# A change to a kernel

A Trainium2 kernel in Tile. Each change is traced through the code before it is run; then its result is given, and at the end why.

## The inputs

From the reference program:

~~~python
D_MODEL = 1024
BATCH = 1
SEQ = 1024
DEPTH = 1
N_HEADS = 8
HEAD_DIM = 64
ATT_WIDTH = N_HEADS * HEAD_DIM
PATTERNS = ((128, 1), (512, 4), (2048, 16))
SSM_GROUPS = 16
SSM_GROUP_CH = 16
SSM_WIDTH = SSM_GROUPS * SSM_GROUP_CH
SSM_STATE = 64
D_FF = 2048
CONV_W = 3
IN_WIDTH = 3 * ATT_WIDTH + SSM_WIDTH + 2 * D_MODEL
EPS = 1e-6
NEG_INF = -1e30
kernel_name = "gated_dilated_attn_s5_hybrid_block"
_drawn_inputs = setup_inputs
def setup_inputs(seed: int = 0) -> dict:
    key = jax.random.key(seed)
    ks = jax.random.split(key, 32)
    f32 = jnp.float32
    L, D, G, N, C = DEPTH, D_MODEL, SSM_GROUPS, SSM_STATE, SSM_GROUP_CH
    nrm = lambda k, shape, sc: jax.random.normal(k, shape, f32) * sc
    inp = {}
    inp["x"] = nrm(ks[0], (BATCH, SEQ, D), 1.0)
    inp["c"] = nrm(ks[1], (BATCH, D), 1.0)
    inp["w_ada"] = nrm(ks[2], (L, D, 6 * D), 0.5 * D ** -0.5)
    inp["b_ada"] = nrm(ks[3], (L, 6 * D), 0.02)
    inp["g_mix"] = 1.0 + nrm(ks[4], (L, D), 0.02)
    inp["w_in"] = nrm(ks[5], (L, D, IN_WIDTH), D ** -0.5)
    inp["b_gate"] = nrm(ks[6], (L, 2 * D), 0.02)
    inp["a_re"] = -0.5 + nrm(ks[7], (L, G, N), 0.01)
    inp["a_im"] = jnp.pi * jnp.arange(N, dtype=f32)[None, None, :] + nrm(ks[8], (L, G, N), 0.01)
    inp["log_dt"] = jax.random.uniform(ks[9], (L, G), f32, math.log(1e-3), math.log(1e-1))
    inp["b_re"] = nrm(ks[10], (L, G, N, C), (2 * C) ** -0.5)
    inp["b_im"] = nrm(ks[11], (L, G, N, C), (2 * C) ** -0.5)
    inp["c_re"] = nrm(ks[12], (L, G, C, N), (2 * N) ** -0.5)
    inp["c_im"] = nrm(ks[13], (L, G, C, N), (2 * N) ** -0.5)
    inp["d_skip"] = nrm(ks[14], (L, SSM_WIDTH), 1.0)
    inp["w_glu"] = nrm(ks[15], (L, SSM_WIDTH, SSM_WIDTH), SSM_WIDTH ** -0.5)
    inp["b_glu"] = nrm(ks[16], (L, SSM_WIDTH), 0.02)
    inp["w_proj_att"] = nrm(ks[17], (L, ATT_WIDTH, D), ATT_WIDTH ** -0.5)
    inp["w_proj_ssm"] = nrm(ks[18], (L, SSM_WIDTH, D), SSM_WIDTH ** -0.5)
    inp["w_out"] = nrm(ks[19], (L, D, D), D ** -0.5)
    inp["g_ffn"] = 1.0 + nrm(ks[20], (L, D), 0.02)
    inp["w_up"] = nrm(ks[21], (L, D, 2 * D_FF), D ** -0.5)
    inp["w_conv"] = nrm(ks[22], (L, CONV_W, D_FF), CONV_W ** -0.5)
    inp["b_conv"] = nrm(ks[23], (L, D_FF), 0.02)
    inp["w_down"] = nrm(ks[24], (L, D_FF, D), D_FF ** -0.5)
    inp["g_final"] = 1.0 + nrm(ks[25], (D,), 0.02)
    return inp
def setup_inputs(seed=0):
    import zlib
    import numpy as np
    out = dict(_drawn_inputs(seed))
    spreads = {}
    factors = {'b_ada': 3.139,
     'g_mix': 8.0,
     'b_gate': 8.0,
     'a_re': 64.0,
     'a_im': 64.0,
     'log_dt': 64.0,
     'b_re': 64.0,
     'b_im': 64.0,
     'c_re': 64.0,
     'c_im': 64.0,
     'b_glu': 30.879,
     'g_ffn': 8.0,
     'b_conv': 23.106,
     'g_final': 7.808}
    for name, (base, spread) in spreads.items():
        noise = np.random.default_rng([zlib.crc32(name.encode()), seed]).standard_normal(out[name].shape)
        drawn = base * np.exp(spread * noise) if base else spread * noise
        out[name] = __import__('jax').numpy.asarray(drawn.astype(out[name].dtype))
    for name, factor in factors.items():
        out[name] = (out[name] * factor).astype(out[name].dtype)
    return out
~~~

## The kernel

This version passes the check below. Parts that the changes do not touch are left out, as marked.

~~~python
import math
from contextlib import ExitStack
import numpy as np
import concourse.bass as bass
import concourse.tile as tile
from concourse import mybir
from concourse.masks import make_identity
F32 = mybir.dt.float32
R32 = mybir.dt.float32r
AF = mybir.ActivationFunctionType
OP = mybir.AluOpType
PSUM = bass.MemoryType.PSUM
P = 128
D = 1024
S = 1024
KT = D // P
HF = 512
NH = 8
HD = 64
G = 16
NS = 64
C = 16
ND = KT // 2
T = 8
J = S // T
# ... lines 26 to 36 left out
U2A, U2B = 7.5, 3.0
ADA1 = 8.0
FIN = 5.0
PREP = 4
ORD0 = ("a11", "s2", "a12", "s3", "s1", "s4", "a22")
AT0 = (-7, -7, -5, -5, -3, -3, 0)
MORE = (0, 1, 2)
QLOAD = ((-7, -7, -4, -3, -1, 1, 3), (-9, -8, -4, -2, 10, 0, 15))
QHI = ((-5, -3, 0, 2, 3, 5, 6), (-7, -5, -2, 0, 12, 2, 17))
# ... lines 46 to 52 stand in the diff
S5_LAG, S5_Y = 2.0, (3.0, 8.0)
LEVEL, LEVEL_COL, LO_LAG = 0.9, 0.007, 1.4
C_BADA, C_GMIX, C_GFFN, C_GFIN, C_BGATE, C_BGLU, C_BCONV, C_WCONV = 0, 48, 56, 64, 72, 88, 90, 106
NCOL = 154
TWO_PI = 2.0 * math.pi
PI_1 = 6.28125
PI_2 = float(np.float32(np.round((TWO_PI - PI_1) * 2 ** 20) / 2 ** 20))
PI_3 = TWO_PI - PI_1 - PI_2
MAGIC = 1.5 * 2.0 ** 23
PI_IN = 3.1415925
class Weights:
    def __init__(self, b, items):
        self.b, self.items = b, items
        self.raw, self.done, self.nl, self.ns = {}, {}, 0, 0
        self.slow, self.pending, self.held, self.second = False, None, {}, 0
        self.wide = self.limit = len(items)
    def _load_to(self, n):
        b = self.b
        while self.nl < min(n, self.limit):
            ap, cols = self.items[self.nl]
            second = self.nl % 2 == 1 and self.nl >= self.second
            if self.held.get(second, -1) >= self.ns:
# ... lines 75 to 79 left out
                t = b.raw.tile([P, 1024], F32, name="wraw", tag="wraw")
            b.nc.sync.dma_start(t[:, :cols], ap)
            self.raw[self.nl] = t
            self.nl += 1
    def _split_to(self, n):
        b, nc = self.b, self.b.nc
        while self.ns < min(n, len(self.items)):
            self.finish()
            self._load_to(self.ns + 1)
            cols = self.items[self.ns][1]
            raw = self.raw.pop(self.ns)
            if self.ns >= self.small and ((self.ns - self.small) % 3 == 0 or self.wide + 2 <= self.ns < self.wide + 4 or
                                          self.ns >= len(self.items) - 2):
                w = b.A([P, 2, 1024], R32, "whA")
            else:
                w = b.whl.tile([P, 2, 1024], R32, name="whl", tag="whl")
# ... lines 96 to 98 left out
            self.pending = self._parts(w, raw, cols, lo, 256 if self.slow else cols, self.ns)
            b.spawn(self.pending)
    def _parts(self, w, raw, cols, lo, step, n):
        nc = self.b.nc
        for c in range(0, cols, step):
            cs = slice(c, c + step)
            nc.scalar.activation(w[:, 0, cs], raw[:, cs], AF.Copy)
            if step == cols:
                yield LO_LAG
            lo.tensor_sub(w[:, 1, cs], raw[:, cs], w[:, 0, cs].bitcast(F32))
            if c + step == cols:
                self._load_to(n + 2)
            yield 0.8
    def finish(self):
        if self.pending is not None:
            self.b.drain(self.pending)
            for _ in self.pending:
                pass
            self.pending = None
    def get(self, i):
        self._split_to(i + 1)
        if self.ns == i + 1:
            self.finish()
        return self.done.pop(i)
    def prefetch(self, n):
        self._split_to(n)
class Builder:
    def __init__(self, tc, I, O):
        self.tc, self.nc, self.I, self.O = tc, tc.nc, I, O
        self.clock = 0.0
        self.bg = []
    def unit(self, us):
        self.clock += us
        for t in list(self.bg):
            while t in self.bg and t[1] <= self.clock:
                try:
                    t[1] = self.clock + next(t[0])
                except StopIteration:
                    self.bg.remove(t)
    def spawn(self, gen, delay=0.0):
        self.bg.append([gen, self.clock + delay])
    def drain(self, *gens):
        for t in list(self.bg):
            if not gens or t[0] in gens:
                for _ in t[0]:
                    pass
                self.bg.remove(t)
        if self.bg and not gens:
            self.drain()
    def ps(self, tag):
        return self.psum.tile([P, HF], F32, name="ps_" + tag, tag=tag, bufs={"mm": 2, "s": 2, "t": 2, "o": 2}[tag])
    def A(self, shape, dt, name="pgA"):
        return self.pgA.tile(shape, dt, name=name, tag="A")
    def B(self, shape, dt, name="pgB"):
        return self.pgB.tile(shape, dt, name=name, tag="B")
    def tp(self, dt=F32, shape=None):
        return self.tpp.tile(shape or [P, HF], dt, name="tp", tag="tp")
    def mm3(self, ps, wh, wl, xh, xl, first, last):
        nc = self.nc
        nc.tensor.matmul(ps, wh, xh, start=first, stop=False)
        nc.tensor.matmul(ps, wh, xl, start=False, stop=False)
        nc.tensor.matmul(ps, wl, xh, start=False, stop=last)
    def group(self, ps, w, kt, X, hf, c0=0):
# ... lines 162 to 166 left out
    def part(self, ps, w, x, cs):
        for k in range(KT // 2):
            xh, xl = x(k)
            ws = slice(k * P, (k + 1) * P)
            self.mm3(ps, w[:, 0, ws], w[:, 1, ws], xh[:, cs], xl[:, cs], k == 0, k == KT // 2 - 1)
            self.unit(0.65 * (cs.stop - cs.start) / HF)
    def run(self, gen):
        for us in gen:
            self.unit(us)
def body(tc, I, O, dbg=None):
    b = Builder(tc, I, O)
    nc = tc.nc
    with ExitStack() as ctx:
        ctx.enter_context(tc.manual_schedule())
        cst = ctx.enter_context(tc.tile_pool(name="cst", bufs=1))
        b.whl = ctx.enter_context(tc.tile_pool(name="whl", bufs=2))
        b.pgA = ctx.enter_context(tc.tile_pool(name="pgA", bufs=17))
        b.pgB = ctx.enter_context(tc.tile_pool(name="pgB", bufs=6))
        b.raw = ctx.enter_context(tc.tile_pool(name="raw", bufs=1))
        b.psum = ctx.enter_context(tc.tile_pool(name="psum", bufs=1, space=PSUM))
# ... lines 187 to 189 left out
        cols = cst.tile([P, NCOL], F32, name="cols")
        nc.sync.dma_start(cols, I["cols"])
        b.cols = cols
        pk = ExitStack()
        pkl = pk.enter_context(tc.tile_pool(name="pkl", bufs=1))
        KL = [pkl.tile([P, 2, S], R32, name=f"KL{i}") for i in range(2)]
# ... lines 196 to 199 left out
        pg1 = p1.enter_context(tc.tile_pool(name="pg1", bufs=1))
        b.tpp = p1.enter_context(tc.tile_pool(name="tp1", bufs=3))
        xs = [b.B([P, S], F32, "xk") if k < 6 else pg1.tile([P, S], F32, name=f"x{k}") for k in range(KT)]
        spar = cst.tile([P, 3, G], F32, name="spar")
        items = []
        for p in range(1, 4):
            items += [(I["wq"][p], 1024), (I["wk"][p], 1024)]
        items += [(I["wus"][1], 1024)]
        i_att = len(items) + 5
        att_order = "g0 g1 g2 p0 p1 p2 g3 p3 g4 p4 g5 p5 g6 p6 g7 p7".split()
        for it in att_order:
            m = int(it[1])
            items += [(I["wga"][m], 1024) if it[0] == "g" else (I["wpa"][m], 512)]
        i_mrg = len(items)
        merge_order = "g0 g1 g2 g3 glu g4 p0 g5 p2 g6 p4 g7 p6".split()
        for it in merge_order:
            items += [(I["wglu"], 512) if it == "glu" else (I["wgs"][int(it[1])], 1024) if it[0] == "g" else
                      (I["wps"][int(it[1]) // 2], 512)]
        i_out = len(items)
        items += [(I["wout"][m], 1024) for _ in range(2) for m in range(KT)]
        i_up = len(items)
        items += [(I["wup"][j], 1024) for j in (0, FT // 2, FT, FT + FT // 2)]
        W = Weights(b, items)
        W.wide, W.small, W.vec = i_up, i_out, i_mrg + 4
        W.second = i_att
        ident = cst.tile([P, P], F32, name="ident")
        make_identity(nc, ident)
        b.nones = cst.tile([P, P], F32, name="nones")
        nc.vector.memset(b.nones, -1.0)
        b.epsc = cst.tile([P, 1], F32, name="epsc")
        nc.vector.memset(b.epsc, EPS)
        mod = cst.tile([P, 48], F32, name="mod")
        gs1 = cst.tile([P, KT], F32, name="gs1")
        gs2 = cst.tile([P, KT], F32, name="gs2")
        mcol = cst.tile([P, 16, 4], F32, name="mcol")
# ... lines 235 to 237 left out
        for _ in range(WARM):
            nc.tensor.matmul(wps[:, :P], b.nones, b.nones, start=True, stop=True)
        halves = [slice(0, HF), slice(HF, S)]
        rr = pg1.tile([P, S], F32, name="rr")
        rows, raws = {}, {}
        def load_row(j):
            if j % 2 == 0:
                page = b.A([P, 2, D], F32, "ada")
                rows[j], rows[j + 1] = page[:, 0], page[:, 1]
            nc.sync.dma_start(rows[j], I["wada"][j * P:(j + 1) * P])
        def load_w(i):
            t = b.raw.tile([P, 1024], F32, name="wraw", tag="wraw") if i % 2 else \
                pg1.tile([P, 1024], F32, name="wvx", tag="wvx")
            src = I["w0"][i] if i < 4 else I["wv"][i - 4]
            for cs in halves if i == 0 else [slice(0, 1024)]:
                nc.sync.dma_start(t[:, cs], src[:, cs])
# ... lines 254 to 260 stand in the diff
        def split_hi(i):
            raw = raws.pop(i)
            w = b.whl.tile([P, 2, 1024], R32, name="whl", tag="whl") if i == 1 else b.A([P, 2, 1024], R32, "whA")
            nc.scalar.activation(w[:, 0], raw, AF.Copy)
            return w, lambda: nc.vector.tensor_sub(w[:, 1], raw, w[:, 0].bitcast(F32))
        def xg_hi(k, parts):
            if k not in xg:
                xg[k] = b.A([P, 2, S], R32, "xg")
            for hs in parts:
                nc.scalar.activation(xg[k][:, 0, hs], xs[k][:, hs], AF.Copy, scale=gs1[:, k:k + 1])
        def row_dot(j):
            row = rows.pop(j)
            ada_dot(nc, mod, j, row, csil)
        def load_x(k):
            load_row(KT + k)
            nc.sync.dma_start(xs[k], I["xT"][k])
            if k in (0, 1):
                load_w(k)
        for k in range(3):
# ... lines 280 to 298 stand in the diff
                w, low = split_hi(k // 2)
                w0.append(w)
            row_dot(KT + k)
            nc.vector.tensor_scalar(gs1[:, k:k + 1], mod[:, KT + k:KT + k + 1], base[:, k:k + 1],
                                    cols[:, C_GMIX + k:C_GMIX + k + 1], op0=OP.add, op1=OP.mult)
            xg_hi(k, [slice(0, S)])
            if low:
                low()
        def prep_b(k, parts=(slice(0, S),)):
            for hs in parts:
                nc.vector.scalar_tensor_tensor(xg[k][:, 1, hs], xs[k][:, hs], gs1[:, k:k + 1],
                                               xg[k][:, 0, hs].bitcast(F32), op0=OP.mult, op1=OP.subtract)
        def prep_first():
            row_dot(KT)
            nc.vector.tensor_scalar(gs1[:, 0:1], mod[:, KT:KT + 1], base[:, 0:1], cols[:, C_GMIX:C_GMIX + 1],
                                    op0=OP.add, op1=OP.mult)
            xg_hi(0, halves[:1])
            raw = raws.pop(0)
            w = b.whl.tile([P, 2, 1024], R32, name="whl", tag="whl")
            w0.append(w)
            for hs in halves:
                nc.scalar.activation(w[:, 0, hs], raw[:, hs], AF.Copy)
                if hs.start == 0:
                    xg_hi(0, halves[1:])
            low = lambda hs: nc.vector.tensor_sub(w[:, 1, hs], raw[:, hs], w[:, 0, hs].bitcast(F32))
            prep_b(0, halves[:1])
            low(halves[0])
            prep_b(0, halves[1:])
            return lambda: low(halves[1])
        def root(_):
            q, r = ssq[:, 0], ssq[:, 1]
            nc.scalar.activation(r, q, AF.Abs_reciprocal_sqrt, bias=b.epsc, scale=1.0 / D)
            t = b.tp()[:, :KT]
# ... lines 332 to 337 stand in the diff
            for i in range(4):
                nc.scalar.activation(diag[h2][:, i * P:(i + 1) * P], ident, AF.Copy, scale=ssq[:, 1, 4 * h2 + i:4 * h2 + i + 1])
        def spread_b(h2):
# ... lines 341 to 348 stand in the diff
        load_x(3)
        prep_a(1)
        rest()
        for k in range(KT):
            if k + 4 < KT:
# ... lines 354 to 375 stand in the diff
                w = w0[k // 2][:, :, o + t * P:o + (t + 1) * P]
# ... lines 377 to 435 stand in the diff
            nc.scalar.activation(x, x, AF.Identity, bias=bias0[:, t:t + 1])
            return x
        usd = [b.dram.tile([P, T, J], F32, name=f"usd{q}") for q in range(2)]
        ur = {}
        V = []
        def put_v(t):
            if not V:
# ... lines 443 to 452 stand in the diff
            QK[p] = (qs, kh, KL[p % 2])
        def put_q(p, hf, ps):
            qs, hs = QK[p][0], halves[hf]
            nc.scalar.activation(qs[0:64, 0, hs], ps[0:64], AF.Copy, scale=-0.125)
            nc.scalar.activation(qs[64:128, 1, hs], ps[64:128], AF.Copy, scale=-0.125)
            yield 0.7
            nc.vector.scalar_tensor_tensor(qs[64:128, 0, hs], ps[0:64], -0.125, qs[0:64, 0, hs].bitcast(F32),
                                           op0=OP.mult, op1=OP.subtract)
            yield 1.3
            nc.vector.scalar_tensor_tensor(qs[0:64, 1, hs], ps[64:128], -0.125, qs[64:128, 1, hs].bitcast(F32),
                                           op0=OP.mult, op1=OP.subtract)
        def put_k(p, hf, ps):
            (_, kh, kl), hs = QK[p], halves[hf]
            nc.scalar.activation(kh[0:64, 0, hs], ps[0:64], AF.Copy)
            nc.scalar.activation(kh[64:128, 1, hs], ps[64:128], AF.Copy)
# ... lines 468 to 470 left out
            nc.vector.tensor_sub(kl[64:128, 1, hs], ps[64:128], kh[64:128, 1, hs].bitcast(F32))
            yield 0.7
            nc.vector.tensor_copy(kh[64:128, 0, hs], kh[0:64, 0, hs].bitcast(F32))
            yield 0.7
            nc.vector.tensor_copy(kh[0:64, 1, hs], kh[64:128, 1, hs].bitcast(F32))
        def put_us(m, hf, ps):
            if hf == 0:
                ur[m] = b.B([P, T, J], F32, "usr")
            nc.scalar.activation(ur[m][:, :, hf * 64:(hf + 1) * 64], ps.rearrange("p (j t) -> p t j", t=T), AF.Copy)
# ... lines 480 to 516 stand in the diff
                        W.prefetch(k // 3)
                o = (k % 2) * 512
                for t in range(4 * hf, 4 * hf + 4):
# ... lines 520 to 528 stand in the diff
        pS = p2.enter_context(tc.tile_pool(name="pS", bufs=1))
        b.tpp = p2.enter_context(tc.tile_pool(name="tp2", bufs=2))
        near = b.B([P, 2, HF], F32, "near")
        far = pS.tile([P, HF], F32, name="far")
# ... lines 533 to 540 stand in the diff
        del us0, x
        def U(k, hf):
            return u[k][:, 0, hf * HF:(hf + 1) * HF], u[k][:, 1, hf * HF:(hf + 1) * HF]
        iw = 0
        def gen_qk(p):
            i = iw + 2 * (p - 1)
            qk_tiles(p)
            for j, put in enumerate((put_q, put_k)):
                w = W.get(i + j)
                W.prefetch(i + j + 2)
                for hf in range(2):
                    ps = b.ps("mm")
                    yield from b.group(ps, w, KT, U, hf)
                    b.spawn(put(p, hf, ps))
        def gen_us():
            i = iw + 6
            w = W.get(i)
# ... lines 558 to 561 left out
        Oat = []
# ... lines 563 to 569 left out
        def Oa(k, hf):
            return Oat[k][:, 0, hf * HF:(hf + 1) * HF], Oat[k][:, 1, hf * HF:(hf + 1) * HF]
        def gen_3a():
            for n, it in enumerate(att_order):
# ... lines 574 to 576 left out
                w = W.get(iw3 + n)
                W.prefetch(iw3 + n + 2)
                if it[0] == "g" and m % 2 == 0:
                    Tm.append(b.A([P, 2, S], F32, "Tm"))
                tm = Tm[m // 2][:, m % 2]
                for hf in range(2):
                    hs = slice(hf * HF, (hf + 1) * HF)
                    if it[0] == "g":
                        ps = b.ps("mm")
                        yield from b.group(ps, w, KT, U, hf)
                        nc.scalar.activation(tm[:, hs], ps, AF.Sigmoid, bias=cols[:, C_BGATE + m:C_BGATE + m + 1])
                    else:
                        ps = b.ps("s")
                        yield from b.group(ps, w, 4, Oa, hf)
# ... lines 591 to 597 stand in the diff
        pk.close()
        if dbg == "att":
            for p in range(4):
                for q in range(2):
                    nc.sync.dma_start(O["dbg"][p, q], Oat[p][:, q].bitcast(F32))
            return
        b.raw2 = ctx.enter_context(tc.tile_pool(name="raw2", bufs=1))
        p3 = ExitStack()
        pC = p3.enter_context(tc.tile_pool(name="pC", bufs=3))
# ... lines 607 to 613 left out
        coeff = s5_coefficients(nc, spar, pw, ff, AA, b.tp()[:, :8 * G].rearrange("p (i g) -> p i g", g=G))
        s5 = S5(b, I, pw, ff, AA, ident, usd, pC1, zs, cols)
        b.spawn(s5.chain(coeff))
        b.run(fill)
        Oat = None
        iw = iw3 + 2 * KT
        h = []
        def load_h(m):
            ht = b.B([P, S], F32, "h") if m < 6 else b.E([P, S], F32, "h")
            nc.sync.dma_start(ht, I["xT"][m])
            h.append(ht)
        merged, sgs = [], {}
        def gate_ssm(m, wg):
            if m % 2 == 0:
                page = b.A([P, 2, S], F32, "sg")
                sgs[m], sgs[m + 1] = page[:, 0], page[:, 1]
            sig = sgs[m]
            for hf in range(2):
                ps = b.ps("mm")
                b.run(b.group(ps, wg, KT, U, hf))
                nc.scalar.activation(sig[:, hf * HF:(hf + 1) * HF], ps, AF.Sigmoid,
                                     bias=cols[:, C_BGATE + KT + m:C_BGATE + KT + m + 1])
# ... lines 636 to 638 left out
        def proj_ssm(m0, wp, more):
            for e in range(2):
                merged.append(b.A([P, 2, S], R32, "merged"))
            for hf in range(2):
                hs = slice(hf * HF, (hf + 1) * HF)
                for e in range(2):
# ... lines 645 to 651 left out
                    nc.scalar.activation(mt[:, 0, hs], t, AF.Copy)
                    for fn in lows:
                        fn()
                    lows[:] = [lambda mt=mt, t=t, hs=hs: nc.vector.tensor_sub(mt[:, 1, hs], t, mt[:, 0, hs].bitcast(F32))]
                more()
            del sgs[m0], sgs[m0 + 1]
        def gen_ada():
            order = list(range(16, 24)) + list(range(32, 40))
            ld = []
            for n in range(len(order) + 2):
                if n < len(order):
                    ld.append(b.B([P, D], F32, "adaB"))
                    nc.scalar.dma_start(ld[n], I["wada"][order[n] * P:(order[n] + 1) * P])
                yield 1.6
                if n >= 2:
                    ada_dot(nc, mod, order[n - 2], ld[n - 2], csl)
                yield 1.6
        def add_bias(j0, j1):
            nc.vector.tensor_add(mod[:, j0:j1], mod[:, j0:j1], cols[:, C_BADA + j0:C_BADA + j1])
        def gen_ada2(j0, pace, ahead):
            page = b.A([P, 2, D], F32, "cpage")
            load_c(b, page[:, 0])
            ld = []
            def load():
                ld.append(b.A([P, 2, D], F32, "ada2"))
                wa = I["wada"]
# ... lines 678 to 691 left out
        for n, it in enumerate(merge_order):
            w = W.get(iw + n)
            if it == "glu":
                b.drain()
# ... lines 696 to 708 left out
            else:
                if n == len(merge_order) - 1:
                    b.drain()
# ... lines 712 to 715 left out
        b.drain()
        for fn in lows:
# ... lines 718 to 821 left out
        def gen_ada1(j0, pace):
            page = b.A([P, 2, D], F32, "ada1")
# ... lines 824 to 831 left out
        for hf in range(2):
# ... lines 833 to 841 left out
            if hf == 0:
                b.drain(ga2)
            b.spawn(gen_u2b() if hf else gen_u2a(), U2B if hf else U2A)
        edge = cst.tile([P, 2, 2], F32, name="edge")
        page = {}
# ... lines 847 to 924 left out
        def add(n, name):
            a11, a12, a21, a22 = [raws[n][e][:, q * HF:(q + 1) * HF] for e in range(2) for q in range(2)]
            v = nc.vector
            if n not in scr:
                scr[n] = b.whl.tile([P, 4, HF], F32, name="scr", tag="whl")
            if name == "s2":
                v.tensor_add(scr[n][:, 0], a21, a22)
                v.tensor_sub(scr[n][:, 1], scr[n][:, 0], a11)
            elif name == "s3":
                v.tensor_sub(scr[n][:, 2], a11, a21)
            elif name == "s4":
                v.tensor_sub(scr[n][:, 3], a12, scr[n][:, 1])
        def prep(n, name):
            if name[0] == "a":
                src = raws[n][int(name[1]) - 1][:, int(name[2]) * HF - HF:int(name[2]) * HF]
            else:
                src = scr[n][:, int(name[1]) - 1]
# ... lines 942 to 952 left out
        def at(p, fn, *a):
# ... lines 954 to 1012 left out
        ws = [W.get(i_up), W.get(i_up + 1)]
        page[0] = b.A([P, 2, S], F32, "f")
# ... lines 1015 to 1018 left out
        for hf in range(2):
# ... lines 1020 to 1047 left out
        hp = {}
# ... lines 1049 to 1080 left out
        def finish(n, e, hf, c, hs=None):
# ... lines 1082 to 1092 left out
            last = j == ND - 1 and (hf == 1 or e == 1)
# ... lines 1094 to 1103 left out
        def product(n, name, ps, first, cs=slice(0, HF), keep=False):
            a, o = prods[name]
            w, x = half[n, a] if keep else half.pop((n, a)), op(o)
            for k in range(KT // 2):
                xh, xl = x(k)
                ws = slice(k * P, (k + 1) * P)
# ... lines 1110 to 1135 left out
                bank[n, "A"] = b.ps("mm")
# ... lines 1137 to 1191 left out
        b.drain()
# ... lines 1193 to 1212 left out
def rms_of(b, acc, ends):
    ps = b.ps("o")[:, :acc.shape[-1]]
    b.nc.tensor.matmul(ps, b.nones, acc, start=True, stop=False)
    for n, x in enumerate(ends):
        b.nc.tensor.matmul(ps, b.nones, x, start=False, stop=n == len(ends) - 1)
    list(rsqrt_of(b, acc, ps))
def rsqrt_of(b, r, ps):
    nc = b.nc
    nc.scalar.activation(r, ps, AF.Abs_reciprocal_sqrt, bias=b.epsc, scale=-1.0 / D)
    t = b.tp()[:, :r.shape[-1]]
    nc.scalar.activation(t, r, AF.Square, scale=math.sqrt(0.5 / D))
    yield
    nc.vector.scalar_tensor_tensor(t, ps, -EPS * D, t, op0=OP.add, op1=OP.mult)
    nc.vector.scalar_tensor_tensor(r, t, 1.5, r, op0=OP.add, op1=OP.mult)
def mod_a(nc, hi, x, t, gs, r, sh):
    nc.vector.scalar_tensor_tensor(t, x, gs, r, op0=OP.mult, op1=OP.mult)
    nc.scalar.activation(hi, t, AF.Identity, bias=sh)
def mod_b(nc, hi, lo, t, sh):
    nc.vector.scalar_tensor_tensor(lo, t, sh, hi.bitcast(F32), op0=OP.add, op1=OP.subtract)
def load_c(b, t):
    c = b.I["c"]
    b.nc.sync.dma_start(t, bass.AP(tensor=c.tensor, offset=c.offset, ap=[[0, P], [1, D]]))
def silu_of(b, page):
    b.nc.scalar.activation(page[:, 1], page[:, 0], AF.Sigmoid)
    b.nc.vector.tensor_mul(page[:, 1], page[:, 1], page[:, 0])
    return page[:, 1]
def ada_dot(nc, mod, j, a, csil):
    nc.vector.tensor_tensor_reduce(out=a, in0=a, in1=csil, op0=OP.mult, op1=OP.add, scale=1.0, scalar=0.0,
                                   accum_out=mod[:, j:j + 1])
def cmul(nc, orr, oi, ar, ai, br, bi, t0, t1):
    v = nc.vector
    v.tensor_mul(t0, ar, br)
    v.tensor_mul(t1, ai, bi)
    v.tensor_sub(orr, t0, t1)
    v.tensor_mul(t0, ar, bi)
    v.tensor_mul(t1, ai, br)
    v.tensor_add(oi, t0, t1)
def s5_coefficients(nc, spar, pw, ff, AA, sc):
    v, a = nc.vector, nc.scalar
    lr, li, ld = spar[:, 0], spar[:, 1], spar[:, 2]
    dt, mag, ang, kk, rr, sn, cn, t0 = [sc[:, i] for i in range(8)]
    t1, den, nr, hh = dt, rr, kk, ang
    yield 1.5
    a.activation(dt, ld, AF.Exp)
    v.tensor_mul(t0, lr, dt)
    a.activation(mag, t0, AF.Exp)
    v.tensor_mul(ang, li, dt)
    v.tensor_scalar(kk, ang, 1.0 / TWO_PI, MAGIC, op0=OP.mult, op1=OP.add)
    v.tensor_scalar(kk, kk, -MAGIC, None, op0=OP.add)
    v.scalar_tensor_tensor(rr, kk, -PI_1, ang, op0=OP.mult, op1=OP.add)
    v.scalar_tensor_tensor(rr, kk, -PI_2, rr, op0=OP.mult, op1=OP.add)
    v.scalar_tensor_tensor(rr, kk, -PI_3, rr, op0=OP.mult, op1=OP.add)
    v.tensor_scalar(rr, rr, PI_IN, -PI_IN, op0=OP.min, op1=OP.max)
    a.activation(sn, rr, AF.Sin)
    a.activation(hh, rr, AF.Sin, scale=0.5)
    yield 1.5
    v.tensor_mul(t0, hh, hh)
    v.tensor_scalar(cn, t0, -2.0, 1.0, op0=OP.mult, op1=OP.add)
# ... lines 1271 to 1274 left out
    v.tensor_scalar(nr, pw[:, 0, 1], -1.0, None, op0=OP.add)
    ni = pw[:, 1, 1]
    v.tensor_mul(t0, lr, lr)
    v.tensor_mul(t1, li, li)
    v.tensor_add(den, t0, t1)
    v.reciprocal(den, den)
    v.tensor_mul(t0, nr, lr)
    v.tensor_mul(t1, ni, li)
    v.tensor_add(t0, t0, t1)
    v.tensor_mul(ff[:, 0], t0, den)
    v.tensor_mul(t0, ni, lr)
    v.tensor_mul(t1, nr, li)
    v.tensor_sub(t0, t0, t1)
    v.tensor_mul(ff[:, 1], t0, den)
    yield 1.5
    for n in (1, 2, 4):
        t0, t1 = sc[:, 0:n], sc[:, 4:4 + n]
        bc = [pw[:, i, n:n + 1].to_broadcast([P, n, G]) for i in range(2)]
        cmul(nc, pw[:, 0, n + 1:2 * n + 1], pw[:, 1, n + 1:2 * n + 1], pw[:, 0, 1:n + 1], pw[:, 1, 1:n + 1],
             bc[0], bc[1], t0, t1)
        yield 1.5
    v.tensor_copy(AA[:, :, 0], pw[:, :, 8])
    for l in range(6):
        cmul(nc, AA[:, 0, l + 1], AA[:, 1, l + 1], AA[:, 0, l], AA[:, 1, l], AA[:, 0, l], AA[:, 1, l],
# ... lines 1299 to 1305 stand in the diff
    def load_near(h):
        nc.sync.dma_start(near[:, h % 2], b.I["bt"][h, :, HF:])
    def chunks(i):
        return [(i + 1) * P] if i < 4 else [(i - 3) * P, HF]
    later = {}
    def score(step, job, e, c):
        p, h2, j = job
        i = 2 * j + e
        if e == 0 and c == 0:
            hd = 2 * p + h2
            if j == 0:
                if hd > 0:
                    nc.sync.dma_start(far, b.I["bt"][hd, :, :HF])
            if j == 1 and hd + 1 < NH:
                load_near(hd + 1)
            st[job] = pS.tile([P, (4 * j + 3) * P], F32, name=f"S{j}", tag=f"S{j}")
        qs, kh, kl = QK[p]
# ... lines 1323 to 1328 left out
        ps = b.ps("s")
        qsl = slice(i * P, (i + 1) * P)
        nc.tensor.matmul(ps[:, :ch[c]], qs[:, h2, qsl], kh[:, h2, k0:k1], start=True, stop=False)
        nc.tensor.matmul(ps[:, :ch[c]], qs[:, h2, qsl], kl[:, h2, k0:k1], start=False, stop=True)
        mc = mcol[:, (h2 * 4 + j) * 2 + e]
        nc.vector.tensor_tensor_reduce(out=tl[:, k0:k1], in0=ps[:, :ch[c]],
                                       in1=near[:, h2, (3 - i) * P + k0:(3 - i) * P + k1] if i < 4 else
                                       (near[:, h2, (3 - i) * P + k0:(3 - i) * P + k1] if c else
                                        far[:, (7 - i) * P + k0:(7 - i) * P + k1]),
                                       op0=OP.add, op1=OP.min, scale=1.0, scalar=3e38, accum_out=mc[:, c:c + 1])
        if c == len(ch) - 1:
            if c == 1:
                nc.vector.tensor_tensor(mc[:, 0:1], mc[:, 0:1], mc[:, 1:2], op=OP.min)
            def soft():
                nc.scalar.activation(tl, tl, AF.Exp, bias=mc[:, 0:1], scale=-1.0, accum_out=mc[:, 2:3])
            def norm():
                nc.vector.reciprocal(mc[:, 3:4], mc[:, 2:3])
                nc.gpsimd.tensor_scalar(tl, tl, mc[:, 3:4], 0.0, op0=OP.mult, op1=OP.add)
            later.setdefault(step + 1, []).append(soft)
            later.setdefault(step + 2, []).append(norm)
# ... lines 1349 to 1352 left out
    def transpose(step, g):
        job, jj = blist[g]
        p, h2, j = job
        sl = st[job]
        tps = b.ps("t")
        o1 = (2 * j + 1) * P
        last = jj == j
        src = [2 * jj * P, o1 + 2 * jj * P]
        src += [o1 + (2 * jj + 1) * P] if last else [(2 * jj + 1) * P, o1 + (2 * jj + 1) * P]
        for n, o in enumerate(src):
            nc.tensor.transpose(tps[:, n * P:(n + 1) * P], sl[:, o:o + P], ident)
        w = len(src) * P
        pt = b.B([P, 2, HF], R32, "PT")
        nc.scalar.activation(pt[:, 0, :w], tps[:, :w], AF.Copy)
        later.setdefault(step + 1, []).insert(
            0, lambda: nc.vector.tensor_sub(pt[:, 1, :w], tps[:, :w], pt[:, 0, :w].bitcast(F32)))
        PT[g] = pt
    def pv(g):
        job, jj = blist[g]
        p, h2, j = job
        pt = PT.pop(g)
# ... lines 1374 to 1376 left out
        last = jj == j
        for q in range(2):
            nc.tensor.matmul(o[:, 0:256], V[p][:, 2 * jj, h2], pt[:, q, 0:256], start=(jj == 0 and q == 0), stop=False)
        for q in range(2):
            if last:
                nc.tensor.matmul(o[:, P:256], V[p][:, 2 * jj + 1, h2], pt[:, q, 256:384], start=False, stop=q == 1)
            else:
                nc.tensor.matmul(o[:, 0:256], V[p][:, 2 * jj + 1, h2], pt[:, q, 256:512], start=False, stop=False)
        if last:
            if h2 == 0 and j == 0:
                Oat.append(b.A([P, 2, S], R32, "Oat"))
# ... lines 1388 to 1394 stand in the diff
            del ops[job]
    nb = len(blist)
    cpos = 0
    fills = 0
    lead = LEAD
    for g in range(-lead, nb):
        for fn in later.pop(g, []):
            fn()
        want = (g + lead + 3) * FILL_PACE
# ... lines 1404 to 1407 left out
        while fills < want:
            us = next(fill)
            if us is None:
                fills = 10 ** 9
            else:
                b.unit(us)
# ... lines 1414 to 1416 left out
        while cpos < len(clist) and cpos < (g + lead + 1) * SCORE_PACE - 1e-6:
# ... lines 1418 to 1421 left out
    while fills < 10 ** 9:
        us = next(fill)
        if us is None:
            break
        b.unit(us)
class S5:
    def __init__(self, b, I, pw, ff, AA, ident, usd, pool, zs, cols):
        self.b, self.I, self.pw, self.ff, self.AA, self.ident, self.usd = b, I, pw, ff, AA, ident, usd
        self.pool, self.zs, self.cols = pool, zs, cols
        self.z, self.yd = {}, {}
    def chain(self, coeff):
        b, nc, I = self.b, self.b.nc, self.I
# ... lines 1434 to 1436 left out
        nc.scalar.dma_start(bc, I["sbc"])
        dsk = self.pool.tile([C, G], F32, name="dsk")
        nc.scalar.dma_start(dsk, I["dsk"])
# ... lines 1440 to 1442 left out
        for rows, x in ((top, bc[0:64, 2:4]), (low, bc[64:P, 1:3])):
            v.tensor_scalar(x, x, -1.0, None, op0=OP.mult)
        BX, CX, CY, BY = [bc[:, i] for i in range(4)]
        dg = self.pool.tile([C, G, C], F32, name="dg")
        v.tensor_mul(dg, self.ident[0:C, None, 0:C].to_broadcast([C, G, C]), dsk[:, :, None].to_broadcast([C, G, C]))
        fb = [ff[:, i, :, None].to_broadcast([P, G, C]) for i in range(2)]
        t = b.tp()
        t0 = t[:, 0:256].rearrange("p (g c) -> p g c", g=G)
        t1 = t[:, 256:512].rearrange("p (g c) -> p g c", g=G)
        v.tensor_mul(t0, BX, fb[0])
        v.tensor_mul(t1, BY, fb[1])
        v.tensor_add(bb[:, 0], t0, t1)
        v.tensor_mul(t0, BY, fb[0])
        v.tensor_mul(t1, BX, fb[1])
        v.tensor_sub(bb[:, 1], t0, t1)
        yd = [b.dram.tile([P, 8, J], F32, name=f"yd{q}") for q in range(2)]
        yield 1.5
        U8 = [b.B([P, 8, J], F32, "U8") for _ in range(2)]
        def load_u8():
            for q in range(2):
                for t in range(T):
                    src = self.usd[q][:, t].rearrange("(g c) j -> c g j", c=C)
                    bl = T - 1 - t
                    nc.scalar.dma_start(U8[q][bl * C:(bl + 1) * C], src)
                    if t % 2:
                        yield 1.0
        b.spawn(load_u8())
        Vt = b.A([P, G, T, C], F32, "Vt")
        tt = b.C([P, S], F32, "tt")
        tw = tt.rearrange("p (g t c) -> p g t c", g=8, t=T)
        W1T = {}
        ready = set()
# ... lines 1475 to 1513 left out
        L, TP = {}, {}
# ... lines 1515 to 1520 left out
        def scan(q):
            gs = slice(8 * q, 8 * q + 8)
            for l, j0, cnt in sweep:
                d = 1 << l
                dst = L[q][:, :, j0::2 * d][:, :, :cnt]
                src = L[q][:, :, j0 - d::2 * d][:, :, :cnt]
# ... lines 1527 to 1583 left out
        nc.scalar.activation(w, w, AF.Sigmoid, scale=2.0 * math.sqrt(2.0 / math.pi))
# ... lines 1585 to 1615 left out
def bias_table():
    p = np.arange(P)[:, None]
    d = p - np.arange(S)[None] + (S - P)
    mult = (d <= 128).astype(np.int64) + ((d % 4 == 0) & (d <= 512)) + ((d % 16 == 0) & (d <= 2048))
# ... lines 1620 to 1625 left out
def layout(x, c, w_ada, b_ada, g_mix, w_in, b_gate, a_re, a_im, log_dt, b_re, b_im, c_re, c_im, d_skip,
           w_glu, b_glu, w_proj_att, w_proj_ssm, w_out, g_ffn, w_up, w_conv, b_conv, w_down, g_final):
    A = np.ascontiguousarray
# ... lines 1629 to 1635 left out
    w0 = np.concatenate([win[:, :P], win[:, aw:aw + P], win[:, 3 * aw:3 * aw + G * C]], axis=1)
# ... lines 1637 to 1661 left out
def kernel(**inputs):
# ... lines 1663 to 1666 left out
    I = {k: nc.dram_tensor("in_" + k, v.shape, mybir.dt.from_np(v.dtype), kind="ExternalInput").ap()
# ... lines 1668 to 1674 left out
~~~

## The check

Each version is built for the chip and then run in the instruction-level simulator with its race detector on. The run must end, and the outputs must be finite and agree with the reference within bounds. A version can fail by a data race, a semaphore race, a deadlock, NaN or inf, wrong values, a read of memory that it has not written, or a refusal by the build. The simulator fills memory that was never written with NaN and refuses most reads of bytes that still belong to an earlier tile. Tile gives a tile its slot at its first write; tiles of one tag take their slots in the order in which the code first writes them, while other ready work may be reordered; a deadlock over slots is found when the kernel is built.

## Change 1, to the kernel above

~~~diff
--- before.py
+++ after.py
@@ -46,7 +46,8 @@
 EPS = 1e-6
 BIG = 1e30
 WARM = 31
-DOTS = ((4, 5), (5, 1), (5, 4), (6, 0), (6, 2), (6, 4), (6, 6), (7, 1))
+DOTS = ((7, 1), (7, 4))
+U_PACE = 1.5
 A2PACE, A2AHEAD, A2DELAY = 8.0, 2, 0.0
 LEAD, FILL_PACE, SCORE_PACE = 9, 1.55, 1.2
 SLOW_PACE, LAST_PACE, SLOW_END = 1.52, 0.5, 60
@@ -254,7 +255,7 @@
             raws[i] = t
         def split_w(i):
             raw = raws.pop(i)
-            w = b.whl.tile([P, 2, 1024], R32, name="whl", tag="whl") if i == 5 else b.A([P, 2, 1024], R32, "whA")
+            w = b.whl.tile([P, 2, 1024], R32, name="whl", tag="whl") if i == 7 else b.A([P, 2, 1024], R32, "whA")
             nc.scalar.activation(w[:, 0], raw, AF.Copy)
             nc.vector.tensor_sub(w[:, 1], raw, w[:, 0].bitcast(F32))
             return w
@@ -280,19 +281,20 @@
             load_x(k)
         nc.sync.dma_start(spar, I["spar"])
         xnp = {}
-        ssq = pg1.tile([P, 2, KT], F32, name="ssq")
+        ssq = pg1.tile([P, 3, KT], F32, name="ssq")
         b0 = {k: b.ps(tag) for k, tag in zip(((1, 0), (2, 0), (0, 0), (3, 0), (1, 1), (2, 1), (0, 1)),
                                              ("s", "s", "t", "t", "mm", "mm", "o"))}
         w0, xg = [], {}
         base = pg1.tile([P, KT], F32, name="base")
         nc.vector.tensor_scalar(base, cols[:, KT:2 * KT], 1.0, None, op0=OP.add)
         def load_xn(n):
-            if n in (0, 2):
+            if n % 2 == 0:
                 page = b.A([P, 2, D], F32, "xn")
                 xnp[n], xnp[n + 1] = page[:, 0], page[:, 1]
-            nc.sync.dma_start(xnp[n % 4], I["xn"][n])
+            nc.sync.dma_start(xnp[n], I["xn"][n])
         def square(n):
-            nc.scalar.activation(xnp[n % 4], xnp[n % 4], AF.Square, accum_out=ssq[:, 0, n:n + 1])
+            x = xnp.pop(n)
+            nc.scalar.activation(x, x, AF.Square, accum_out=ssq[:, 0, n:n + 1])
         def prep_a(k):
             low = None
             if k % 2 == 0:
@@ -332,6 +334,7 @@
             nc.scalar.activation(t, r, AF.Square, scale=math.sqrt(0.5 / D))
             nc.vector.scalar_tensor_tensor(t, q, EPS * D, t, op0=OP.add, op1=OP.mult)
             nc.vector.scalar_tensor_tensor(r, t, -1.5, r, op0=OP.add, op1=OP.mult)
+            nc.vector.tensor_scalar(ssq[:, 2], r, -1.0, None, op0=OP.mult)
         diag = {}
         def spread_a(h2):
             diag[h2] = b.tp()
@@ -341,8 +344,14 @@
             ps = b.ps("o")
             nc.tensor.matmul(ps, b.nones, diag.pop(h2), start=True, stop=True)
             nc.scalar.activation(rr[:, halves[h2]], ps, AF.Copy)
+        t0, t0_pages = {}, []
+        def keep(i, ps):
+            if not t0_pages:
+                t0_pages.extend(b.A([P, 4, HF], F32, "t0") for _ in range(2))
+            t0[i] = t0_pages[i[0] // 2][:, 2 * (i[0] % 2) + i[1]]
+            nc.scalar.activation(t0[i], ps, AF.Copy)
         late = {}
-        for fn, at in ((row_dot, DOTS), (root, ((7, 0),)), (spread_a, ((7, 2),))):
+        for fn, at in ((row_dot, DOTS), (root, ((7, 2),))):
             for a, kn in enumerate(at):
                 late.setdefault(kn, []).insert(0, (fn, a))
         rest = prep_first()
@@ -354,22 +363,22 @@
                 load_x(k + 4)
                 if k + 4 in (4, 6):
                     load_w((k + 4) // 2)
-            if 3 <= k < 7:
-                load_row(2 * k - 6)
-                load_row(2 * k - 5)
-            if 2 <= k < 6:
-                for n in (2 * k - 4, 2 * k - 3):
-                    if n > 3:
-                        square(n - 4)
-                    load_xn(n)
+            for n in {2: (0, 1), 3: (2, 3), 4: (4, 5), 5: (6, 7)}.get(k, ()):
+                load_xn(n)
+            for n in {4: (0, 1), 5: (2, 3), 6: (4, 5)}.get(k, ()):
+                square(n)
+            if k == 5:
+                load_w(4)
+            for n in {5: (0, 1), 6: (2, 3)}.get(k, ()):
+                load_row(n)
             if k + 1 < KT:
                 prep_b(k + 1)
             if k + 2 < KT:
                 prep_a(k + 2)
             elif k == 6:
-                for n in range(4, KT):
+                for n in (6, 7):
                     square(n)
-                load_w(4)
+                wv = [split_w(4)]
                 load_w(5)
             o = (k % 2) * 512
             for n, ((t, hf), ps) in enumerate(b0.items()):
@@ -377,59 +386,68 @@
                 for fn, a in late.get((k, n), []):
                     fn(a)
                 b.mm3(ps, w[:, 0], w[:, 1], xg[k][:, 0, halves[hf]], xg[k][:, 1, halves[hf]], k == 0, k == KT - 1)
+                if k == KT - 1:
+                    keep((t, hf), ps)
                 b.unit(0.65)
-            del xg[k]
-        spread_b(0)
+        b0.clear()
+        del ps
         b.drain()
-        u = []
-        t0 = {}
-        for e in range(2):
-            page = b.A([P, 4, HF], F32, "t0")
-            for j in range(4):
-                t0[2 * e + j // 2, j % 2] = page[:, j]
-        del page
+        t0_pages.clear()
+        u = [xg[k] for k in range(KT)]
+        xg.clear()
         def scale_r(*ii):
             for i in ii:
-                nc.vector.tensor_mul(t0[i], b0.pop(i), rr[:, halves[i[1]]])
+                nc.vector.tensor_mul(t0[i], t0[i], rr[:, halves[i[1]]])
         def u_a(k, hf):
             hs = halves[hf]
             mod_a(nc, u[k][:, 0, hs], xs[k][:, hs], xs[k][:, hs], gs1[:, k:k + 1], rr[:, hs], mod[:, k:k + 1])
         def u_b(k, hf):
             hs = halves[hf]
             mod_b(nc, u[k][:, 0, hs], u[k][:, 1, hs], xs[k][:, hs], mod[:, k:k + 1])
-        def u_half(k, hf, *between):
-            u_a(k, hf)
-            scale_r(*between)
-            u_b(k, hf)
-        nc.vector.tensor_add(mod[:, 0:KT], mod[:, 0:KT], cols[:, 0:KT])
+        taken = set()
+        def gen_u():
+            last = None
+            for hf in range(2):
+                for k in range(KT):
+                    while (k, hf) not in taken:
+                        yield 0.6
+                    u_a(k, hf)
+                    if last:
+                        u_b(*last)
+                    if last and last[1]:
+                        xs[last[0]] = None
+                    last = k, hf
+                    yield U_PACE
+            yield 0.7
+            u_b(*last)
+            xs[last[0]] = None
         shl = pg1.tile([P, KT, 2], R32, name="shl")
-        nc.vector.tensor_copy(shl[:, :, 0], mod[:, 0:KT])
-        nc.vector.tensor_sub(shl[:, :, 1], mod[:, 0:KT], shl[:, :, 0].bitcast(F32))
-        wv = [split_w(4)]
-        load_w(6)
-        bps = b.ps("o")
-        for k in range(KT):
-            o = (k % 2) * 512
-            w = w0[k // 2][:, :, o:o + 512]
-            nc.tensor.matmul(bps[0:2], shl[:, k], w[:, 0], start=k == 0, stop=False)
-            nc.tensor.matmul(bps[0:1], shl[:, k, 0:1], w[:, 1], start=False, stop=k == KT - 1)
-        del w
-        w0 = None
-        u.append(b.A([P, 2, S], R32, "u"))
-        u_half(0, 0, (1, 0))
-        u.append(b.A([P, 2, S], R32, "u"))
-        u_half(1, 0, (2, 0))
-        scale_r((0, 0), (3, 0))
-        brow = b.tp()
-        nc.scalar.activation(brow[0:2], bps[0:2], AF.Copy)
+        brow, bps = {}, {}
         bias0 = pg1.tile([P, 4], F32, name="bias0")
-        def bias_cols():
-            cps = b.ps("o")
-            for t in range(4):
-                nc.tensor.transpose(cps[:, 2 * t:2 * t + 2], brow[0:2, t * P:(t + 1) * P], ident[0:2, 0:2])
-            bcp = pg1.tile([P, 8], F32, name="bcp")
-            nc.scalar.activation(bcp, cps[:, 0:8], AF.Copy)
-            nc.vector.tensor_add(bias0, bcp[:, 0::2], bcp[:, 1::2])
+        vb = cst.tile([P, 8], F32, name="vb")
+        def shift():
+            nc.vector.tensor_add(mod[:, 0:KT], mod[:, 0:KT], cols[:, 0:KT])
+            nc.vector.tensor_copy(shl[:, :, 0], mod[:, 0:KT])
+            nc.vector.tensor_sub(shl[:, :, 1], mod[:, 0:KT], shl[:, :, 0].bitcast(F32))
+        def rows_of(n, ws, tag="o"):
+            ps = b.ps(tag)
+            for k in range(KT):
+                o = (k % 2) * 512
+                w = ws[k // 2][:, :, o:o + 512]
+                nc.tensor.matmul(ps[0:2], shl[:, k], w[:, 0], start=k == 0, stop=False)
+                nc.tensor.matmul(ps[0:1], shl[:, k, 0:1], w[:, 1], start=False, stop=k == KT - 1)
+                b.unit(0.43)
+            brow[n] = b.tp()
+            nc.scalar.activation(brow[n][0:2], ps[0:2], AF.Copy)
+        def bias_cols(n, width, out, tag="o"):
+            cps = b.ps(tag)
+            row = brow.pop(n)
+            for t in range(HF // width):
+                nc.tensor.transpose(cps[:width, 2 * t:2 * t + 2], row[0:2, t * width:(t + 1) * width], ident[0:2, 0:2])
+            bcp = b.tp()
+            m = 2 * HF // width
+            nc.scalar.activation(bcp[:width, :m], cps[:width, :m], AF.Copy)
+            nc.vector.tensor_add(out[:width], bcp[:width, 0:m:2], bcp[:width, 1:m:2])
         QK = {}
         def add_bias0(t, hf):
             x = t0.pop((t, hf))
@@ -443,10 +461,11 @@
                 V.extend(b.A([P, 8, 2, P], R32, "V") for _ in range(4))
             src = vps[t].rearrange("p (h d) -> p h d", h=8)
             for p in range(4):
-                nc.scalar.activation(V[p][:, t, :, 0:HD], src[:, 2 * p:2 * p + 2], AF.Copy)
-            yield
+                nc.scalar.activation(V[p][:, t, :, 0:HD], src[:, 2 * p:2 * p + 2], AF.Copy, scale=ssq[:, 2, t:t + 1])
+            yield 0.7
             for p in range(4):
-                nc.vector.tensor_sub(V[p][:, t, :, HD:P], src[:, 2 * p:2 * p + 2], V[p][:, t, :, 0:HD].bitcast(F32))
+                nc.vector.scalar_tensor_tensor(V[p][:, t, :, HD:P], src[:, 2 * p:2 * p + 2], ssq[:, 2, t:t + 1],
+                                               V[p][:, t, :, 0:HD].bitcast(F32), op0=OP.mult, op1=OP.subtract)
         def qk_tiles(p):
             qs = b.A([P, 2, S], R32, "QS")
             kh = b.A([P, 2, S], R32, "KH")
@@ -480,37 +499,58 @@
             if hf == 1:
                 nc.scalar.dma_start(usd[m], ur.pop(m))
         vps = [b.ps(t) for t in ("s", "s", "t", "t")]
+        puts = []
         for hf in range(2):
             for k in range(KT):
                 if hf == 0:
-                    if k % 2 == 0 and k < 6:
-                        wv.append(split_w(5 + k // 2))
-                        if k == 0:
-                            load_w(7)
-                    if 1 < k + 1 < KT:
-                        u.append(b.A([P, 2, S], R32, "u"))
-                        u_half(k + 1, 0, *{3: [(1, 1)], 4: [(2, 1)], 5: [(0, 1)]}.get(k, []))
                     if k == 0:
+                        load_w(6)
+                        load_row(4)
+                        load_row(5)
+                        spread_a(0)
+                        row_dot(2)
+                        row_dot(3)
+                        wv.append(split_w(5))
+                    if k == 1:
+                        load_w(7)
+                        load_row(6)
+                        load_row(7)
+                        spread_b(0)
                         spread_a(1)
-                    if k == 1:
+                        row_dot(4)
+                        scale_r((1, 0))
+                        row_dot(5)
+                    if k == 2:
                         spread_b(1)
+                        wv.append(split_w(6))
+                        row_dot(6)
+                        scale_r((2, 0))
+                        row_dot(7)
+                        shift()
+                        b.spawn(gen_u(), 0.5)
+                    if k == 3:
+                        scale_r((0, 0))
+                    if k == 4:
+                        rows_of("u", w0)
+                        w0.clear()
+                        wv.append(split_w(7))
                     if k == 5:
-                        bias_cols()
+                        scale_r((3, 0), (1, 1))
+                        bias_cols("u", P, bias0)
+                    if k == 6:
+                        scale_r((2, 1))
+                        rows_of("v", wv)
                     if k == 7:
-                        u_half(0, 1)
-                        u_a(1, 1)
+                        scale_r((0, 1))
+                        bias_cols("v", HD, vb)
                 else:
                     if k == 0:
                         qk_tiles(0)
+                    if k in (2, 4):
+                        wv[k // 2 - 1] = None
                     put = put_q(0, k, add_bias0(0, k)) if k < 2 else put_k(0, k - 2, add_bias0(1, k - 2)) if k < 4 \
                         else put_v(k - 4)
-                    if k + 1 < KT:
-                        u_b(k + 1, 1)
-                    next(put)
-                    if k + 2 < KT:
-                        u_a(k + 2, 1)
-                    list(put)
-                    xs[k] = None
+                    b.spawn(put)
                     if k == 3:
                         us0 = [(t - 2, hf, add_bias0(t, hf)) for t, hf in ((2, 0), (2, 1), (3, 0))]
                     if k in (3, 6):
@@ -520,9 +560,13 @@
                     b.mm3(vps[t], u[k][:, 0, t * P:(t + 1) * P], u[k][:, 1, t * P:(t + 1) * P],
                           wv[k // 2][:, 0, o:o + 512], wv[k // 2][:, 1, o:o + 512], k == 0, k == KT - 1)
                     b.unit(0.65)
+                taken.add((k, hf))
             if hf == 0:
                 del xnp
                 vps += [b.ps(t) for t in ("mm", "mm", "o", "o")]
+        b.drain()
+        for t in range(4, 8):
+            list(put_v(t))
         p1.close()
         wv = None
         p2 = ExitStack()
@@ -533,8 +577,6 @@
         nc.sync.dma_start(near[:, 0], I["bt"][0, :, HF:])
         nc.sync.dma_start(far, I["bt"][0, :, :HF])
         W.prefetch(1)
-        for t in range(4, 8):
-            list(put_v(t))
         for x in us0:
             put_us(*x)
         t0.clear()
@@ -591,7 +633,7 @@
                         nc.vector.tensor_mul(tm[:, hs], ps, tm[:, hs])
         fill = gen_fill()
         W.slow = True
-        attention(b, V, QK, Oat, pS, near, far, ident, mcol, fill)
+        attention(b, V, QK, Oat, pS, near, far, ident, mcol, vb, fill)
         W.finish()
         W.slow = False
         p2.close()
@@ -1299,7 +1341,7 @@
              sc[:, 0], sc[:, 1])
         yield 1.5
     v.tensor_scalar(AA[64:P, 1], AA[64:P, 1], -1.0, None, op0=OP.mult)
-def attention(b, V, QK, Oat, pS, near, far, ident, mcol, fill):
+def attention(b, V, QK, Oat, pS, near, far, ident, mcol, vb, fill):
     nc = b.nc
     jobs = [(p, h2, j) for p in range(4) for h2 in range(2) for j in range(4)]
     st = {}
@@ -1388,7 +1430,8 @@
             t = b.tp()
             hp = slice(64 * h2, 64 * h2 + 64)
             nc.scalar.activation(t[0:64, 0:256], o[64:128, 0:256], AF.Copy)
-            nc.vector.tensor_add(t[hp, 256:512], o[0:64, 0:256], t[0:64, 0:256])
+            nc.vector.scalar_tensor_tensor(t[hp, 256:512], o[0:64, 0:256], vb[0:64, 2 * p + h2:2 * p + h2 + 1], t[0:64, 0:256],
+                                           op0=OP.add, op1=OP.add)
             oo = Oat[p][hp, :, 2 * j * P:(2 * j + 2) * P]
             nc.scalar.activation(oo[:, 0], t[hp, 256:512], AF.Copy)
             nc.gpsimd.tensor_sub(oo[:, 1], t[hp, 256:512], oo[:, 0].bitcast(F32))
~~~

### Trace

1. Diff by hunk.
- Constants: `DOTS` shrinks to two entries; `U_PACE` is new.
- `split_w`: the `whl` tile moves from i=5 to i=7.
- `ssq` becomes [P,3,KT]; each xn pair gets its own tag-A page; `root` also writes `ssq[:, 2]`.
- `keep` copies the seven `b0` banks into two A pages `t0`.
- Loads, squares and row loads move; `wv=[split_w(4)]` moves to k=6.
- `u` now reuses the `xg` pages; `gen_u` overwrites them, gated by `taken`.
- `rows_of`/`bias_cols` serve both u and v; `vb` [P,8] is in `cst`.
- `put_v` scales by `ssq[:, 2]`; t=4..7 moves before `p1.close()`.
- `attention` adds `vb` when evacuating `o`.

2. Does V keep its value? `xg` holds x·gs1, so `vps` is the unscaled product. `root` gives r=(0.5−1.5)·|r|=−r in row 1, and `ssq[:, 2]` = −1·that = +r. Column n is the sum of squares of `xn` block n, and block t of V has the same tokens on its partitions. `put_v` writes hi = r·src and lo = r·src − hi. The shift term is missing there and is a constant per head dimension. `norm` makes the probabilities sum to 1, so adding shift·Wv after PV is exact algebra.

3. Is `vb` laid out as read? `bias_cols("v", HD, vb)` has width 64, so t runs 0..7; each transpose takes row[0:2, 64t:64t+64] to cps[:64, 2t:2t+2]. m=16, and strides 0::2 and 1::2 give [64,8]. Row 0 holds sh_hi·(w_hi+w_lo), row 1 sh_lo·w_hi. Column t is head t, read as `vb[0:64, 2*p+h2]`. The operands are one PSUM tensor, one SBUF tensor and a pointer scalar, both SBUF ones starting at partition 0; legal for VectorE. For u, width 128, m=8 fills `bias0` [P,4].

4. Are the accumulation flags sound in `rows_of`? The first matmul, `ps[0:2]` with start, clears the bank and sets bits for the quadrant; `ps[0:1]` then adds to row 0. Row 1 gets only the [0:2] writes. In `bias_cols` each transpose overwrites its own columns. The Trainium skill's PSUM page says clearing removes bits, not data, so earlier columns survive.

5. Are the row dots ready for `shift()`? rows 0,1 at (7,1),(7,4); rows 2,3 at hf0 k=0; 4,5 at k=1; 6,7 at k=2, before `shift()`. `row_dot(a)` takes a=0,1 from DOTS. `root` at (7,2) follows all eight squares (6,7 at k=6).

6. `t0` coverage: `b0` has seven keys, without (3,1). `keep` places (t,hf) at page t//2, index 2(t%2)+hf. `scale_r` is called for (1,0), (2,0), (0,0), (3,0), (1,1), (2,1), (0,1): seven, once each, all before hf1. Half 0 of `rr` is written at k=1 before (1,0); half 1 at k=2 before (1,1) at k=5. (3,1) is never read from `t0`.

7. Can `gen_u` overwrite an `xg` half still to be multiplied? In hf0 the matmuls take columns 0..511 of k, then `taken.add((k, hf))` runs; u_a(k,0) writes only those columns. For hf=1 it is the same with 512..1023. `b0` products finished earlier, and `rows_of` reads `shl`. Could `drain` spin in `while ... not in taken`? `W.finish` drains only its own generator; the bare `b.drain()` comes after (7,1) is added. It completes all of u before `gen_qk`.

8. Tag A, 17 slots. At k=5: cpage, xg0..6, w0[2], w0[3], ada14, xn2, xn4, xn6 gives 14 at peak, with squares and dots freeing some. End of k=6: cpage + 8 xg + 2 w0 + 2 ada + wv4 = 14. `keep` adds 2: 16, then row_dot(1) frees one: 15. hf0: row pair 4/5 gives 16, back to 15, wv5 16, pair 6/7 17, back to 16, wv6 17, then row_dot(7) frees its page and cpage: 15. k=4 releases two w0 pages: 13. hf1: QS gives 14, and KH, first written at k=2 with wv4 read out, 14 again. By k=4, wv4 and wv5 have been read out: 13, and four V pages make 8+1+2+2+4 = 17. Exactly full, not over.

9. The body's `w` still views w0[3], where the old code had `del w`. Would that name hold the slot and make 18? `rest` keeps the first `whl` tile through its closure in the passing code, yet two weights live together in the two-slot `whl` tag later. So a Python name alone does not pin a slot on the printed evidence; release follows the accesses.

10. Tag `whl`, 2 slots: w0[0], w0[1] end at `rows_of("u", w0)` in k=4, then split_w(7) takes one. W.prefetch(1) at hf1 k=3 takes the other. At k=6 `W.prefetch(2)` wants a third while wv[3] is read until k=7. Is it a cycle? The ScalarE copy for weight 1 waits for the k=7 matmuls. Those need `xg[7]`, wv[3] and `vps[4..7]`, all prepared before that copy; no TensorE instruction up to t=7 of k=7 depends on later ScalarE or VectorE work. It is a stall, and the queue then moves. This is the tightest spot.

11. Raw buffers: `wraw` goes 3 (split k=4), 5 (loaded k=6, split hf0 k=0), 7 (loaded k=1, split k=4). `wvx`: 4 loaded k=5, split k=6; 6 loaded hf0 k=0, split k=2. Each load follows the split of its predecessor.

12. PSUM: `b0` is evacuated by `keep` before `vps` takes s,s,t,t. Tag o carries spread, rows and columns in turn, each read out by ScalarE, before `vps` 6,7 in hf1. Tag tp has 3 slots; diagonal, brow and bcp never exceed them. `put_v(4..7)` runs before p1 closes, so `ssq` is live. The space growth is 32 bytes in each of two pools, against removed `bcp`.

13. Weighing: no certain fault found. The riskiest new access is weight 1's first write to `whl` at hf1 k=6, closed because the matmuls `b.mm3(vps[t], ...)` need nothing queued behind it. The second is the full 17 slots at V. The forecast is a pass, with deadlock the main alternative.

Verdict before the run: it passes the check (chance of passing: 80 in 100).

### Result

The version passed the check. It also gave the right result on a Trainium2 chip.

## Why change 1 passed

A near version deadlocked:

~~~text
DeadlockException: Deadlock detected!
Tile V_776 (needed by I-780, InstActivation from kernel.py::464) is waiting for a slot of tag 'A' of pool 'pgA' (bufs=17); all of that tag's slots are held by KH_674, QS_673, V_773, V_774, V_775, t0_432, whA_402, whA_487, whA_533, xg_178, xg_191, xg_204, xg_233, xg_269, xg_301, xg_334, xg_371.
Tile wraw_845 (needed by I-846, InstDMACopy from kernel.py::82) is waiting for a slot of tag 'wraw' (without tag= or offset=, a tile's tag is its name) of pool 'raw' (bufs=1); all of that tag's slots are held by wraw_763.
[cut]
~~~

From that version to this one:

~~~diff
--- before.py
+++ after.py
@@ -537,12 +537,16 @@
                     if k == 5:
                         scale_r((3, 0), (1, 1))
+                        bias_cols("u", P, bias0)
                     if k == 6:
-                        bias_cols("u", P, bias0)
                         scale_r((2, 1))
+                        rows_of("v", wv)
                     if k == 7:
                         scale_r((0, 1))
+                        bias_cols("v", HD, vb)
                 else:
                     if k == 0:
                         qk_tiles(0)
+                    if k in (2, 4):
+                        wv[k // 2 - 1] = None
                     put = put_q(0, k, add_bias0(0, k)) if k < 2 else put_k(0, k - 2, add_bias0(1, k - 2)) if k < 4 \
                         else put_v(k - 4)
@@ -564,6 +568,4 @@
         for t in range(4, 8):
             list(put_v(t))
-        rows_of("v", wv, "s")
-        bias_cols("v", HD, vb, "s")
         p1.close()
         wv = None
~~~

The place that could most easily have broken is tag `A` at `V.extend(... for _ in range(4))`, with `bufs=17`.

When the near version asks for its fourth V page, the message lists 8 xg, QS, KH, 3 V, one t0 and three whA pages. That is 17, so the fourth V page would be the eighteenth. That version calls `rows_of("v", wv, "s")` only after the last `put_v`. All `wv` pages therefore still had a read ahead of them, and `wv[3]` sits in `whl`.

Here `rows_of("v", wv)` runs at hf 0, k=6. In hf 1 the last matmul readers of `wv[0]` and `wv[1]` are at k=1 and k=3, and `wv[k // 2 - 1] = None` drops them at k=2 and k=4, before `put_v(0)` is first stepped. What remains is 8 xg, QS, KH, one t0, `wv[2]` and 4 V: 16 of 17.

The `wraw_845` wait is likely a consequence of the stalled queue. Early `rows_of` without the two `None` assignments was not run, so their separate shares are not known. The deciding rule comes from the code and the message: a page with a reader still to come keeps its slot, and the tag has 17. The deadlocked build gives no program.

The trace in hindsight. Step 8 decided it: it freed `wv4` and `wv5` before V. It never tied this to `rows_of("v", wv)` standing early, nor quoted the `None` line.

False in step 8: "8+1+2+2+4 = 17. Exactly full". The `t0` page for t=0 and 1 has its last reads in the q and k puts, and the message lists only `t0_432`, so the sum is 8+1+1+2+4 = 16. Step 13 repeats it as "the full 17 slots at V".

Step 9 rested on a guess about names. The near message lists no page of `w0`, although `w` still viewed one, which supports it for that view; what a list entry holds stays open. The pass settles for the simulator the `whl` stall of step 10.

To carry over. When a late reader of a set of pages is moved, count the tag's live pages at the next group allocation, including every page whose last read still lies ahead, and check that the read ends before it.
